# A change to a kernel

A Trainium2 kernel in raw Bass. Each change is traced through the code before it is run; then its result is given, and at the end why.

## The inputs

From the reference program:

~~~python
D_MODEL = 2048
BATCH = 1
SEQ = 256
DEPTH = 2
CHUNK = 64
EXPAND = 2
D_INNER = EXPAND * D_MODEL
HEAD_DIM = 128
N_HEADS = D_INNER // HEAD_DIM
N_LEFT_CHUNKS = 8
BAND = (N_LEFT_CHUNKS + 1) * CHUNK
REL_CLIP = 256
N_REL = 2 * REL_CLIP + 1
Q_BLOCK = 128
N_A_LAYERS = DEPTH // 2
N_B_LAYERS = DEPTH - N_A_LAYERS
EPS = 1e-6
NEG_INF = -1e30
N_META = 16
D_MIX = D_MODEL
CONV_W = D_MIX // 4
CONV_K = 31
HEAD_DIM_2 = 64
N_HEADS_2 = (D_MIX // 2) // HEAD_DIM_2
N_KV = 4
GROUP = N_HEADS_2 // N_KV
ATT_W = N_HEADS_2 * HEAD_DIM_2
KV_W = N_KV * HEAD_DIM_2
WINDOW = 128
BLOCK = 128
ROT_DIM = HEAD_DIM_2 // 4
ROPE_THETA = 500000.0
LRU_W = D_MIX // 4
LRU_HEADS = 8
LRU_HEAD_DIM = LRU_W // LRU_HEADS
LRU_CONV_K = 4
LRU_C = 8.0
IN_WIDTHS = (CONV_W, CONV_W, CONV_W,
             ATT_W, KV_W, KV_W, ATT_W,
             LRU_W, LRU_W)
IN_TOTAL = sum(IN_WIDTHS)
OUT_IN = CONV_W + ATT_W + LRU_W
LN_EPS = 1e-5
DEEPNORM_ALPHA = (2.0 * DEPTH) ** 0.25
NEG_INF_2 = -1e30
def setup_inputs(seed=0):
    out = dict(first_inputs(seed))
    for name, value in second_inputs(seed + 1).items():
        if name != "x":
            out[name + "_2"] = value
    return out
def setup_inputs(seed=0):
    import zlib
    import numpy as np
    out = dict(_drawn_inputs(seed))
    spreads = {}
    factors = {'a_norm': 8.0,
     'a_rel_bias': 8.0,
     'kv_norm': 8.0,
     'f_w': 2.912,
     'b_norm': 8.0,
     'final_norm': 2.888,
     'ln_in_g_2': 2.863,
     'conv_dw_b_2': 8.0,
     'conv_ln_g_2': 52.633,
     'conv_ln_b_2': 52.553,
     'conv_pw_b_2': 38.531,
     'attn_sinks_2': 48.367,
     'lru_conv_b_2': 8.0,
     'lru_ba_2': 200.0,
     'lru_bx_2': 64.0,
     'ln_in_b_2': 4.008}
    for name, (base, spread) in spreads.items():
        noise = np.random.default_rng([zlib.crc32(name.encode()), seed]).standard_normal(out[name].shape)
        drawn = base * np.exp(spread * noise) if base else spread * noise
        out[name] = __import__('jax').numpy.asarray(drawn.astype(out[name].dtype))
    for name, factor in factors.items():
        out[name] = (out[name] * factor).astype(out[name].dtype)
    return out
~~~

## The kernel

This version passes the check below. Parts that the changes do not touch are left out, as marked.

~~~python
from contextlib import ExitStack
import concourse.bass as bass
from concourse import mybir
import itertools
import numpy as np
F32 = mybir.dt.float32
F32R = mybir.dt.float32r
ALU = mybir.AluOpType
ACT = mybir.ActivationFunctionType
AX_X = mybir.AxisListType.X
P = 128
D = 2048
KT = D // P
S = 256
# ... lines 15 to 20 left out
PIECES = 4
# ... lines 22 to 33 left out
UNIT0 = {"A": 0, "B": UNITS_ATT + UNITS_OUT}
OUTPUT0 = {"A": 0, "B": UNITS_ATT + OUT_N}
# ... lines 36 to 42 left out
CT = 4
# ... lines 44 to 119 left out
        self.engine, self.sem, self.base, self.done = engine, sem, 0, 0
# ... lines 121 to 126 left out
VECTORS = ["a_norm", "b_norm", "kv_norm", "final_norm", "ln_in_g_2", "ln_in_b_2"]
def part_of(w, s, shape):
    return w[:, s, 0:1, :] if shape == "tile" else w[:, s, :, 0:P]
def build_program(nc, io, const_at):
    with ExitStack() as ctx:
# ... lines 132 to 143 left out
        proj = ctx.enter_context(nc.psum_tensor("proj", [P, 4, 512], F32))
        ps_s = ctx.enter_context(nc.psum_tensor("ps_s", [P, 2, 512], F32))
        ps_t = ctx.enter_context(nc.psum_tensor("ps_t", [P, 2, 512], F32))
        cum_dram = nc.dram_tensor("cumulative_log_forget", (HEADS, S), F32).ap()
        ident, ones = consts[:, 0:P], consts[:, P:2 * P]
        x1 = x_res[:, :, META:T]
# ... lines 150 to 153 left out
        h_kv, h_q = gated[:, 0:KT], gated[:, KT:2 * KT]
# ... lines 155 to 168 left out
        masks = {"A": one.take(384), "B": one.take(384)}
# ... lines 170 to 175 left out
        before = p_t.rearrange("p a b -> p (a b)")
# ... lines 177 to 268 left out
        x_turned = sem("x_turned")
        x_copied = sem("x_copied")
        x_copied_act = sem("x_copied_act")
        vec_turned = sem("vec_turned")
        vec_copied = sem("vec_copied")
# ... lines 274 to 281 left out
        h_hi = sem("h_hi")
        h_split = sem("h_split")
# ... lines 284 to 401 left out
        row_var_ready = sem("row_var_ready")
        row_root_ready = sem("row_root_ready")
        out_ready = sem("out_ready")
        w_of = {
            "A": [io["a_w_in"][0][:, c * INNER:(c + 1) * INNER] for c in range(QKVG)],
            "B": [io["b_w_in"][0][:, 0:INNER], io["kv_w"][:, 0:INNER], io["kv_w"][:, INNER:2 * INNER],
                  io["b_w_in"][0][:, INNER:2 * INNER]],
        }
        w_out_of = {"A": io["a_w_out"][0], "B": io["b_w_out"][0]}
        phases = ("A", "B")
        def gain(vector, k):
            column = VECTORS.index(vector) * KT + k
            return gains[:, column:column + 1]
        pair0 = {"A": 0, "B": PAIRS}
        spare_bank = 2 * ((OUTPUT_2 + LAYER_OUTPUTS * (DEPTH - 1) + O_OUT + OUT_N) % 2)
        SHIFT_BANKS = (((1, ps_t[:, 0, :]), (2, ps_t[:, 1, :]), (3, ps_s[:, 0, :])),
                       ((2, proj[:, spare_bank, :]), (3, proj[:, spare_bank + 1, :])))
        x_banks = [ps_t[:, 0, :], ps_t[:, 1, :], ps_s[:, 1, :], proj[:, 2, :], proj[:, 3, :], ps_s[:, 0, :], ps_t[:, 0, :], ps_t[:, 1, :]]
# ... lines 420 to 436 stand in the diff
                sp.dma_start(dst, c[:, at:at + n]).then_inc(consts_in, 16)
            load_unit(1, w_of["A"][1], 0, 0)
            sp.dma_start(fw, io["f_w"].rearrange("(k p) n -> p k n", p=P)).then_inc(consts_in, 16)
            sp.dma_start(fb, io["f_b"].rearrange("(a n) -> a n", a=1).to_broadcast([P, HEADS])).then_inc(consts_in, 16)
            def load_pair(phase, i, last, first=False):
                unit = UNIT0[phase] + QKVG * i
                n = pair0[phase] + i
                if first:
                    load_unit(unit + 2, w_of[phase][2], 0, i * UNIT_N)
                    sp.wait_ge(cum_copied, 1)
                    sp.dma_start(cum_dram, cum_row).then_inc(cum_stored, 16)
                    sp.wait_ge(cum_stored, 16)
                sp.wait_ge(bias_ready, n + 1)
                if phase == "A":
                    rb = io["a_rel_bias"]
                    src = bass.AP(rb.tensor, rb.offset + 2 * i * REL + (REL - 2 * S + P), [[1, P], [REL, 2], [1, S]])
                else:
                    src = bass.AP(cum_dram.tensor, 2 * i * S, [[0, P], [S, 2], [1, S]])
                sp.dma_start(bias_raw, src).then_inc(bias_landed, 16)
                for c in (3,) if first else (2, 3):
                    load_unit(unit + c, w_of[phase][c], 0, i * UNIT_N)
                if not last:
                    for c in (0, 1):
                        load_unit(unit + QKVG + c, w_of[phase][c], 0, (i + 1) * UNIT_N)
            for phase in phases:
                if phase == "B":
                    for c in (0, 1):
                        load_unit(UNIT0[phase] + c, w_of[phase][c], 0, 0)
# ... lines 465 to 468 left out
                with sp.Fori(0, OUT_N) as j:
                    for half in range(2):
                        load_unit(UNIT0[phase] + UNITS_ATT + 2 * j + half, w_out_of[phase], half * D, j * UNIT_N)
# ... lines 472 to 486 left out
            def rows_of(w, chunk, column):
                rows = w[chunk * PK * P:(chunk + 1) * PK * P, column:column + UNIT_N]
# ... lines 489 to 508 left out
            for l in range(DEPTH):
                w_in, w_out = io["w_in_2"][l], io["w_out_2"][l]
                for unit, column in enumerate(UNIT_COLUMNS):
                    for chunk in range(PIECES):
# ... lines 513 to 521 left out
                        load_piece(rows_of(w_in, chunk, column))
# ... lines 523 to 546 left out
        def _(pool):
            pool.wait_ge(consts_in, 16 * 5)
            for phase in phases:
                if phase == "B":
                    pool.wait_ge(cum_copied, 1)
                with pool.Fori(0, PAIRS) as i:
# ... lines 553 to 559 left out
                    if phase == "A":
# ... lines 561 to 585 left out
        def _(act):
            act.sem_inc(s_added, 1)
            act.sem_inc(o_2_taken, 1)
            def split_hi(unit, s):
                piece = unit * PIECES + s
                act.wait_ge(raw_landed[s], 16 * unit + 16)
                act.wait_ge(pieces_used, piece + 1)
                act.activation(w_hi[:, s], w_raw[:, s], ACT.Copy).then_inc(hi_ready, 1)
# ... lines 594 to 604 left out
                act.activation(norm_root, norm_mean, ACT.Sqrt).then_inc(root_ready, 1)
            def h_his(vector, dst, pairs):
                for pair_of_tiles in pairs:
                    for k in (2 * pair_of_tiles, 2 * pair_of_tiles + 1):
                        m = act.activation(dst[:, k, 0:S], x1[:, k, :], ACT.Identity, scale=gain(vector, k))
                    m.then_inc(h_hi, 1)
            c = io["shape_constants"]
            at, n = const_at["ident"]
            assert const_at["ones"] == (at + n, P)
            act.dma_start(consts[:, 0:2 * P], c[:, at:at + 2 * P]).then_inc(early_in, 16)
            act.dma_start(vec_rows[0:len(VECTORS) * KT, :], io["norm_rows"]).then_inc(early_in, 16)
            act.wait_ge(early_in, 16 * 2)
            act.activation(norm_spare[0:len(VECTORS) * KT, 0:1], vec_rows[0:len(VECTORS) * KT, 0:1], ACT.Copy)
            def copy_x(j):
                act.wait_ge(x_turned, j + 1)
                act.activation(x1[:, 2 * j:2 * j + 2, :], x_banks[j].rearrange("p (k s) -> p k s", k=2), ACT.Copy)\
                   .then_inc(x_copied_act, 1)
            def first_square(j):
# ... lines 623 to 640 stand in the diff
            act.activation(fw_hi, fw, ACT.Copy).then_inc(fw_hi_ready, 1)
            def gated_hi(og0, c):
                act.wait_ge(og_done, og0 + 2 * c + 3)
                act.activation(gated[:, 4 * c:4 * c + 4, 0:S], og[:, 4 * c:4 * c + 4, :], ACT.Copy).then_inc(og_hi, 1)
            def pair(phase, i, last, first=False):
                n = pair0[phase] + i
                unit = UNIT0[phase] + QKVG * i
                output = OUTPUT0[phase] + QKVG * i
                for s in range(PIECES):
                    split_hi(unit + 2, s)
                    if first and phase == "A" and s == 2:
                        root_of(0)
                copy_half(unit + 1, output + 1, 1)
                for s in range(PIECES):
                    split_hi(unit + 3, s)
                act.wait_ge(proj_free, output + 4)
                if first:
                    act.wait_ge(rstd_ready, phases.index(phase) + 1)
# ... lines 659 to 661 left out
                split_hi(unit + 4, 0)
                if last:
                    gated_hi(pair0[phase], 1)
                split_hi(unit + 4, 1)
# ... lines 666 to 670 left out
                split_hi(unit + 4, 2)
                if last:
                    gated_hi(pair0[phase], 2)
                split_hi(unit + 4, 3)
# ... lines 675 to 681 left out
                if not last:
                    for s in range(PIECES):
                        split_hi(unit + 5, s)
# ... lines 685 to 691 left out
            def raw_his(l, pairs):
                dst = raws[l][0]
                for pair_of_tiles in pairs:
                    for k in (2 * pair_of_tiles, 2 * pair_of_tiles + 1):
                        if l == 0:
                            m = act.activation(dst[:, k, META:T], x1[:, k, :], ACT.Identity, scale=raw_gain[:, k:k + 1])
                        else:
                            m = act.activation(dst[:, k, 0:T], x_res[:, k, :], ACT.Identity, scale=vecs[:, l - 1, k:k + 1])
                    m.then_inc(raw_hi_ready, 1)
            for phase in phases:
                r = phases.index(phase)
                if phase == "B":
                    h_his("b_norm", h_q, range(0, 3))
                    act.wait_ge(z_rows_done, 1)
                    act.activation(z_rows, ps_s[0:2 * HEADS, 0, :], ACT.Copy).then_inc(z_rows_copied, 1)
                    h_his("b_norm", h_q, range(3, 4))
                    root_of(r)
                    h_his("b_norm", h_q, range(4, 8))
                    split_hi(UNIT0[phase] + 1, 0)
                    split_hi(UNIT0[phase] + 1, 1)
                    act.wait_ge(gate_exp_in, 1)
                    act.activation(gate_t, gate_u, ACT.Exp, scale=-1.0).then_inc(gate_exp, 1)
                    split_hi(UNIT0[phase] + 1, 2)
                    split_hi(UNIT0[phase] + 1, 3)
# ... lines 716 to 722 left out
                for c in range(8):
                    if 1 <= c < 5:
                        gated_hi(og0, c + 3)
                    split_hi(unit + 1 + c // 4, c % 4)
                def out_update(phase, j, bank, last=False):
# ... lines 728 to 734 left out
                    if last:
                        if phase == "A":
                            h_his("kv_norm", h_kv, (7,))
                        else:
                            raw_his(0, (7,))
                    act.activation(squares, x1[:, bass.ds(2 * j, 2), :], ACT.Square).then_inc(squared, 1)
                out_update(phase, 0, 0)
                with act.Fori(0, (OUT_N - 2) // 2) as m:
                    for jj in range(2):
                        j = 2 * m + 1 + jj
                        u = unit + 2 * j
                        for half in range(2):
                            for s in range(PIECES):
                                split_hi(u + 1 + half, s)
# ... lines 749 to 751 left out
                for s in range(PIECES):
                    split_hi(u + 1, s)
# ... lines 754 to 756 left out
                for s in range(PIECES):
                    pairs = (2 * s, 2 * s + 1) if s < 3 else (6,)
                    if phase == "A":
                        h_his("kv_norm", h_kv, pairs)
                    else:
                        raw_his(0, pairs)
                    split_hi(u + 2, s)
# ... lines 764 to 772 left out
            for l in range(DEPTH):
# ... lines 774 to 800 left out
                def affine(c):
                    act.wait_ge(ln_scaled, 4 * l + c + 1)
                    for k in range(4 * c, 4 * c + 4):
                        m = act.activation(x_res[:, k, :], x_res[:, k, :], ACT.Identity, scale=gain_in[:, k:k + 1],
# ... lines 805 to 855 left out
                def shift_kv(which, dst):
                    act.wait_ge(kv_fixed, 2 * l + which + 1)
                    for t in range(2):
                        m = act.activation(dst[:, t, :], dst[:, t, :], ACT.Identity, bias=raw_sides[:, U_K + which, t, 1:2])
# ... lines 860 to 868 left out
                for t in range(CT):
                    m = act.activation(val[:, t, :], val[:, t, :], ACT.Identity, bias=raw_sides[:, t // 2, t % 2, 1:2])
# ... lines 871 to 873 left out
                for t in range(CT):
                    b = VEC["conv_dw_b"] + t
                    m = act.activation(conv[:, t, live], c_pad[:, t, live], ACT.Identity, scale=tap_columns[:, l, t:t + 1],
# ... lines 877 to 932 left out
                def take_recurrent(t):
# ... lines 934 to 938 left out
                    for n, dst in ((0, lru_r), (1, lru_i)):
                        column = CT * n + t
                        m = act.activation(dst[:, t, :], banks[:, n, 0:T], ACT.Tanh, scale=0.5,
                                           bias=half_gate_b[:, l, column:column + 1])
# ... lines 943 to 954 left out
                for i in range(PAIRS_2):
# ... lines 956 to 964 left out
                    if i == 2:
# ... lines 966 to 968 left out
                        for t in range(CT):
                            b = VEC["lru_conv_b"] + t
                            m = act.activation(rc[:, t, :], r_pad[:, t, 0:T], ACT.Identity, scale=vec[:, w + t:w + t + 1],
# ... lines 972 to 1041 left out
                for t in range(CT):
                    m = act.activation(conv[:, t, live], conv[:, t, live], ACT.Identity, scale=half_ln[:, l, 0, t:t + 1],
# ... lines 1044 to 1060 left out
                for half in range(2):
                    act.wait_ge(pieces_used, p0 + N_PW + half + 1 + PIECES)
                    banks = (ps_t, ps_s)[half]
                    for e in range(2):
                        t = 2 * half + e
                        b = VEC["conv_pw_b"] + t
                        m = act.activation(conv[:, t, live], banks[:, e, live], ACT.Identity, bias=vec[:, b:b + 1])
# ... lines 1068 to 1124 left out
        def _(pe):
            pe.sem_inc(pieces_used, PIECES)
            def multiply(unit, bank, rhs, first=True, last=True, chunk_wait=None, summed=False):
                for s in range(PIECES):
# ... lines 1129 to 1131 left out
                    for kk in range(PK):
                        k = s * PK + kk
                        for t in range(2):
                            cols = slice(t * P, (t + 1) * P)
                            end = k == KT - 1
                            if summed:
                                out = proj[:, 2 * bank + t, 0:S]
                                pe.matmul(out, w_hi[:, s, kk, cols], rhs[:, k, 0:S], start=first and k == 0, stop=False)
                                pe.matmul(out, w_hi[:, s, kk, cols], rhs[:, k, S:512], start=False, stop=False)
                            else:
                                pe.matmul(proj[:, 2 * bank + t, :], w_hi[:, s, kk, cols], rhs[:, k, :],
                                          start=first and k == 0, stop=False)
                            m = pe.matmul(proj[:, 2 * bank + t, 0:S], w_lo[:, s, kk, cols], rhs[:, k, 0:S],
                                          start=False, stop=last and end)
                    m.then_inc(pieces_used, 1)
            def multiply_values(unit, bank, operand_kv):
                for s in range(PIECES):
                    pe.wait_ge(pieces_split, unit * PIECES + s + 1 + PIECES)
                    for kk in range(PK):
                        k = s * PK + kk
                        for t in range(2):
                            hi = operand_kv[:, k, t * P:(t + 1) * P]
                            lo = operand_kv[:, k, S + t * P:S + (t + 1) * P]
                            pe.matmul(proj[:, 2 * bank + t, :], hi, w_both[:, s, kk].rearrange("p a n -> p (a n)"),
                                      start=k == 0, stop=False)
                            m = pe.matmul(proj[:, 2 * bank + t, 0:UNIT_N], lo, w_hi[:, s, kk, :], start=False, stop=k == KT - 1)
                    m.then_inc(pieces_used, 1)
            def norm_sum(n, ready):
                pe.wait_ge(sumsq_ready, ready)
                pe.matmul(ps_t[:, 0, 0:S], ones, sumsq[:, 0, :], start=True, stop=False)
                m = pe.matmul(ps_t[:, 0, 0:S], ones, sumsq[:, 1, :], start=False, stop=True)
                if n < 2:
                    for t in range(2):
                        for a in range(2):
                            m = pe.matmul(ps_t[:, 1, t:t + 1], sumsq[:, a, t * P:(t + 1) * P], ones[:, 0:1],
                                          start=a == 0, stop=a == 1)
                m.then_inc(norm_summed, 1)
            pe.wait_ge(early_in, 16 * 2)
            pe.transpose(ps_s[:, 0, 0:len(VECTORS) * KT], vec_rows[0:len(VECTORS) * KT, :],
                         ident[0:len(VECTORS) * KT, 0:len(VECTORS) * KT]).then_inc(vec_turned, 1)
            for j in range(KT // 2):
                if j % 2 == 0:
                    pe.wait_ge(x_landed[j // 2], 16)
                if j == 5:
# ... lines 1176 to 1181 stand in the diff
                        m = pe.transpose(x_banks[j][:, kk * S + t * P:kk * S + (t + 1) * P],
                                         x_in[:, t, k * P:(k + 1) * P], ident)
                m.then_inc(x_turned, 1)
            def pair(phase, i, last, first=False):
                n = pair0[phase] + i
                unit = UNIT0[phase] + QKVG * i
                output = OUTPUT0[phase] + QKVG * i
                other = h_q if phase == "A" else h_kv
# ... lines 1190 to 1197 stand in the diff
                if first and phase == "A":
                    norm_sum(0, 8)
                pe.wait_ge(proj_free, output + 3)
                multiply_values(unit + 2, 0, other)
                pe.wait_ge(scaled, 3 * n + 2)
                pe.wait_ge(og_done, n + 1)
                for h in range(2):
                    pe.matmul(ps_s[:, h, 0:P], q_t[:, h, 0:P], k_t[:, h, 0:P], start=True, stop=True)
                    m = pe.matmul(ps_s[:, h, P:384], q_t[:, h, P:S], k_t[:, h, :], start=True, stop=True)
                m.then_inc(scores_done, 1)
                multiply(unit + 3, 1, h_q)
                pe.wait_ge(p_ready, n + 1)
                for h in range(2):
                    for c in range(3):
                        m = pe.transpose(ps_t[:, h, c * P:(c + 1) * P], scores[:, h, (0, P, 2 * P)[c]:(0, P, 2 * P)[c] + P], ident)
                m.then_inc(turned, 1)
                if not last:
                    pe.wait_ge(proj_free, output + 5)
                    multiply(unit + 4, 0, h_q)
# ... lines 1217 to 1223 left out
            def gates():
                pe.wait_ge(fw_split, 1)
                for k in range(KT):
                    if k % 2 == 0:
                        pe.wait_ge(h_split, KT // 2 + k // 2 + 1)
# ... lines 1229 to 1260 left out
            for phase in phases:
# ... lines 1262 to 1264 left out
                h0 = 0 if phase == "A" else KT
                pe.wait_ge(proj_free, OUTPUT0[phase] + 1)
                def first_wait(s):
# ... lines 1268 to 1271 left out
                    pe.wait_ge(h_split, h0 + 2 * s + 2)
                multiply(UNIT0[phase], 0, h_q, chunk_wait=first_wait)
# ... lines 1274 to 1295 left out
            def products(out, s, kk, cols, hi, lo, first, last):
                pe.matmul(out, w_hi[:, s, kk, cols], hi, start=first, stop=False)
                pe.matmul(out, w_hi[:, s, kk, cols], lo, start=False, stop=False)
                return pe.matmul(out, w_lo[:, s, kk, cols], hi, start=False, stop=last)
# ... lines 1300 to 1304 left out
            def multiply_piece(banks, operand_2, chunk, first, last, cols, halfway=None, counted=True):
                s = next_split()
                for kk in range(PK):
                    if kk == PK // 2 and halfway is not None:
                        halfway()
                    k = chunk * PK + kk
                    for t in range(2):
                        m = products(banks[:, t, cols], s, kk, slice(t * P, (t + 1) * P), operand_2[0][:, k, cols],
                                     operand_2[1][:, k, cols], first and kk == 0, last and kk == PK - 1)
                if counted:
                    m.then_inc(pieces_used, 1)
            for l in range(DEPTH):
# ... lines 1317 to 1320 left out
                def pieces(output, operand_2, chunks, cols=live, halfway=None, counted=True):
# ... lines 1322 to 1339 left out
                for chunk in range(PIECES):
                    pe.wait_ge(raw_split, OUT_N * l + 2 * chunk + 2)
                    pieces(0, raw, (chunk,), slice(0, RAW_T))
                    if chunk == 1:
                        mean_sums()
                pieces(1, raw, (0, 1, 2, 3), slice(0, RAW_T))
                pieces(2, raw, (0, 1, 2), slice(0, RAW_T))
                square_sums()
                pieces(2, raw, (3,), slice(0, RAW_T))
                for unit in range(3, RAW_UNITS):
                    pieces(unit, raw, (0, 1, 2, 3), slice(0, RAW_T))
# ... lines 1351 to 1363 left out
                for chunk in range(PIECES):
                    pe.wait_ge(in_split, 4 * l + chunk + 1)
                    pieces(U_Q, norm, (chunk,))
                pieces(U_Q + 1, norm, (0, 1, 2, 3))
                pieces(U_Q + 2, norm, (0,))
                turn_values()
                pieces(U_Q + 2, norm, (1,))
                double_meta_values()
                pieces(U_Q + 2, norm, (2, 3))
                pieces(U_Q + 3, norm, (0, 1, 2, 3))
# ... lines 1374 to 1422 left out
                def recurrent_gates():
# ... lines 1424 to 1428 left out
                    for t in range(CT):
# ... lines 1430 to 1432 left out
                        if t == 3:
                            pieces(U_PAIR + 6, norm, (3,), counted=False)
# ... lines 1435 to 1441 left out
                for i in range(PAIRS_2):
# ... lines 1443 to 1446 left out
                    pieces(unit, norm, (0,), cols)
                    if i == 0:
                        score(0)
                        pieces(unit, norm, (1, 2, 3), cols)
# ... lines 1451 to 1459 left out
                    pieces(unit, norm, (1,), cols, halfway=lambda: turn_meta_probabilities(i - 1))
                    head_values(i - 1)
                    pieces(unit, norm, (2,), cols)
# ... lines 1463 to 1470 left out
                    pieces(unit, norm, (3,), cols)
                pe.wait_ge(c_mean_ready, l + 1)
                pieces(U_CGATE, norm, (0,))
                turn_probabilities(7)
                pieces(U_CGATE, norm, (1,), halfway=lambda: turn_meta_probabilities(7))
                head_values(7)
                pieces(U_CGATE, norm, (2, 3))
                pieces(U_CGATE + 1, norm, (0, 1, 2, 3))
                def token_pieces(output, groups):
                    bank = 2 * ((o0 + output) % 2)
                    for group in groups:
# ... lines 1482 to 1484 left out
                        for kk in range(PK):
                            k = group * PK + kk
                            for t in range(2):
                                tokens = slice(META + t * P, META + (t + 1) * P)
                                pe.matmul(proj[:, bank + t, :], y[0][:, k, tokens], w_both[:, s, kk].rearrange("p a n -> p (a n)"),
                                          start=k == 0, stop=False)
                                m = pe.matmul(proj[:, bank + t, 0:UNIT_N], y[1][:, k, tokens], w_hi[:, s, kk, :],
                                              start=False, stop=k == KT - 1)
                        m.then_inc(pieces_used, 1)
                def turn_residual(c):
# ... lines 1495 to 1497 left out
                    for kk in range(4):
                        for t in range(2):
                            m = pe.transpose((ps_t, ps_s)[c % 2][:, t, kk * P:(kk + 1) * P],
                                             x_res[:, 4 * c + kk, META + t * P:META + (t + 1) * P], ident)
                    m.then_inc(residual_turned, 1)
                def project(output, groups):
                    if l + 1 < DEPTH:
                        pieces(output, y, groups)
# ... lines 1506 to 1513 left out
                for banks in (ps_t, ps_s):
                    s = next_split()
                    for e in range(2):
                        for kk in range(CT):
                            m = products(banks[:, e, live], s, kk, slice(e * P, (e + 1) * P), y[0][:, 12 + kk, live],
                                         y[1][:, 12 + kk, live], kk == 0, kk == CT - 1)
# ... lines 1520 to 1540 left out
                if l + 1 == DEPTH:
# ... lines 1542 to 1545 left out
                    for t in range(2):
                        tokens = slice(META + t * P, META + (t + 1) * P)
                        for group in range(PIECES):
# ... lines 1549 to 1551 left out
                            for kk in range(PK):
                                k = group * PK + kk
                                out = proj[:, bank + t, 0:UNIT_N]
                                pe.matmul(out, y[0][:, k, tokens], w_hi[:, s, kk, :], start=k == 0, stop=False)
                                pe.matmul(out, y[0][:, k, tokens], w_lo[:, s, kk, :], start=False, stop=False)
                                m = pe.matmul(out, y[1][:, k, tokens], w_hi[:, s, kk, :], start=False, stop=k == KT - 1)
# ... lines 1558 to 1565 left out
        def _(dve):
# ... lines 1567 to 1571 left out
            def split_lo(unit, s):
                dve.wait_ge(hi_ready, unit * PIECES + s + 1)
                dve.tensor_tensor(w_lo[:, s], w_raw[:, s], w_hi[:, s].bitcast(F32), ALU.subtract).then_inc(pieces_split, 1)
# ... lines 1575 to 1597 left out
                dve.wait_ge(norm_summed, n + 1)
                m = dve.tensor_scalar(norm_mean[:, 0:S], ps_t[:, 0, 0:S], 1.0 / D, EPS, ALU.mult, ALU.add)
                if n < 2:
                    m = dve.tensor_scalar(norm_mean[:, S:S + 2], ps_t[:, 1, 0:2], 1.0 / D, EPS, ALU.mult, ALU.add)
                m.then_inc(mean_ready, 1)
            def reciprocal_of_root(n):
                dve.wait_ge(root_ready, n + 1)
                step(dve.reciprocal(norm_rstd, norm_root))
                refine(norm_rstd, norm_mean, norm_spare).then_inc(rstd_ready, 1)
                dve.wait_ge(rstd_ready, n + 1)
            def h_los(first, vector, dst, pairs):
                for pair_of_tiles in pairs:
                    dve.wait_ge(h_hi, first + pair_of_tiles + 1)
                    for k in (2 * pair_of_tiles, 2 * pair_of_tiles + 1):
                        m = dve.scalar_tensor_tensor(dst[:, k, S:512], x1[:, k, :], gain(vector, k),
                                                     dst[:, k, 0:S].bitcast(F32), ALU.mult, ALU.subtract)
                    m.then_inc(h_split, 1)
            step(dve.memset(sumsq, 0.0))
# ... lines 1616 to 1637 stand in the diff
                dve.wait_ge(og_hi, 8 * r + c + 1)
                chunk = slice(4 * c, 4 * c + 4)
                dve.tensor_tensor(gated[:, chunk, S:512], og[:, chunk, :], gated[:, chunk, 0:S].bitcast(F32), ALU.subtract)\
                   .then_inc(og_split, 1)
            dve.wait_ge(fw_hi_ready, 1)
            dve.tensor_tensor(fw_lo, fw, fw_hi.bitcast(F32), ALU.subtract).then_inc(fw_split, 1)
            def pair(phase, i, last, first=False):
                n = pair0[phase] + i
                unit = UNIT0[phase] + QKVG * i
                output = OUTPUT0[phase] + QKVG * i
                for s in range(PIECES):
                    split_lo(unit + 2, s)
                    if first and phase == "A" and s == 2:
                        mean_squares(0)
                        reciprocal_of_root(0)
                        dve.wait_ge(proj_free, output + 3)
                        scale_by_rstd(q_t, SCALE)
                take_scaled(output + 1, 1, k_t)
                for s in range(PIECES):
                    split_lo(unit + 3, s)
# ... lines 1658 to 1663 left out
                split_lo(unit + 4, 0)
# ... lines 1665 to 1669 left out
                split_lo(unit + 4, 1)
# ... lines 1671 to 1679 left out
                split_lo(unit + 4, 2)
                if last:
                    gated_lo(phases.index(phase), 2)
                split_lo(unit + 4, 3)
# ... lines 1684 to 1686 left out
                if not last:
                    split_lo(unit + 5, 0)
                dve.wait_ge(tanh_done, n + 1)
                dve.scalar_tensor_tensor(tanh_g, tanh_g, 1.0, g_t, ALU.add, ALU.mult).then_inc(silu_ready, 1)
                if not last:
                    for s in range(1, PIECES):
                        split_lo(unit + 5, s)
# ... lines 1694 to 1721 left out
            def raw_parts_los(l):
                dve.wait_ge(raw_parts_hi, l + 1)
                hi, lo = raws[l]
                dve.tensor_tensor(lo[:, :, T:RAW_T], raw_columns, hi[:, :, T:RAW_T].bitcast(F32), ALU.subtract)
                if l == 0:
                    dve.tensor_tensor(lo[:, :, 0:META], raw_meta, hi[:, :, 0:META].bitcast(F32), ALU.subtract)
            def raw_los(l, pairs):
                hi, lo = raws[l]
                for pair_of_tiles in pairs:
                    dve.wait_ge(raw_hi_ready, OUT_N * l + pair_of_tiles + 1)
                    for k in (2 * pair_of_tiles, 2 * pair_of_tiles + 1):
                        if l == 0:
                            m = dve.scalar_tensor_tensor(lo[:, k, META:T], x1[:, k, :], raw_gain[:, k:k + 1],
                                                         hi[:, k, META:T].bitcast(F32), ALU.mult, ALU.subtract)
                        else:
                            m = dve.scalar_tensor_tensor(lo[:, k, 0:T], x_res[:, k, :], vecs[:, l - 1, k:k + 1],
                                                         hi[:, k, 0:T].bitcast(F32), ALU.mult, ALU.subtract)
# ... lines 1739 to 1761 left out
            for phase in phases:
                r = phases.index(phase)
                if phase == "B":
                    h_los(KT // 2, "kv_norm", h_kv, (7,))
                    split_lo(UNIT0[phase], 3)
                    dve.wait_ge(squared, 8 * (r + 1))
                    dve.tensor_tensor(sumsq, sumsq, squares, ALU.add).then_inc(sumsq_ready, 1)
                    h_los(KT, "b_norm", h_q, range(0, 3))
                    mean_squares(r)
                    h_los(KT, "b_norm", h_q, range(3, 4))
                    reciprocal_of_root(r)
                    h_los(KT, "b_norm", h_q, range(4, 8))
                    split_lo(UNIT0[phase] + 1, 0)
                    split_lo(UNIT0[phase] + 1, 1)
                    forget_gates()
                    split_lo(UNIT0[phase] + 1, 2)
                    split_lo(UNIT0[phase] + 1, 3)
# ... lines 1779 to 1787 left out
                for c in range(8):
                    if 1 <= c < 5:
                        gated_lo(r, c + 3)
                    split_lo(unit + 1 + c // 4, c % 4)
                    if c == 0:
                        gate_heads(pair0[phase] + PAIRS - 1, 2 * (PAIRS - 1))
                def out_update(j, bank, last=False):
                    output = OUTPUT0[phase] + UNITS_ATT + j
                    xs = x1[:, bass.ds(2 * j, 2), :]
# ... lines 1797 to 1806 left out
                    if phase == "B":
# ... lines 1808 to 1811 left out
                        for t in range(2):
                            column = VECTORS.index("final_norm") * KT + 2 * j + t
                            m = dve.scalar_tensor_tensor(ln_sums[:, t:t + 1, META:T], x1[:, bass.ds(2 * j + t, 1), :],
                                                         gains[:, bass.ds(column, 1)], ln_sums[:, t:t + 1, META:T],
# ... lines 1816 to 1829 left out
                with dve.Fori(0, (OUT_N - 2) // 2) as m:
                    for jj in range(2):
                        j = 2 * m + 1 + jj
                        u = unit + 2 * j
                        for half in range(2):
                            for s in range(PIECES):
                                split_lo(u + 1 + half, s)
# ... lines 1837 to 1839 left out
                for s in range(PIECES):
                    split_lo(u + 1, s)
# ... lines 1842 to 1844 left out
                for s in range(PIECES):
                    pairs = (2 * s, 2 * s + 1) if s < 3 else (6,)
                    if phase == "A":
                        h_los(KT // 2, "kv_norm", h_kv, pairs)
                    else:
                        raw_los(0, pairs)
                    if s < 3:
                        split_lo(u + 2, s)
                out_update(j, 1, last=True)
                if phase == "B":
                    split_lo(u + 2, 3)
            dve.wait_ge(squared, 24)
            dve.tensor_tensor(sumsq, sumsq, squares, ALU.add).then_inc(sumsq_ready, 1)
            def over(row, n):
                return row.unsqueeze(1).to_broadcast([P, n, row.shape[-1]])
            next_lo = itertools.count(PIECE_2 + PIECES)
            def lo(count):
                for _ in range(count):
                    p = next(next_lo)
# ... lines 1864 to 1870 stand in the diff
                vec = vecs[:, l, :]
                (in_hi, in_lo), (y_hi, y_lo) = norms[l], ys[l]
                live = slice(0 if l + 1 < DEPTH else META, T)
                def centre(c):
                    if l == 0:
                        if c == 0:
                            dve.tensor_tensor(x_res[:, :, 0:META], x_res[:, :, 0:META],
                                              ln_mu[:, 0:META].unsqueeze(1).to_broadcast([P, KT, META]), ALU.subtract)
                        for k in range(4 * c, 4 * c + 4):
                            m = dve.scalar_tensor_tensor(x1[:, k, :], x1[:, k, :], gain("final_norm", k), ln_mu[:, META:T],
                                                         ALU.mult, ALU.subtract)
                    else:
                        chunk = x_res[:, 4 * c:4 * c + 4, :]
                        m = dve.tensor_tensor(chunk, chunk, over(ln_mu, 4), ALU.subtract)
                    m.then_inc(centred, 1)
                def add_squares(n):
                    dve.wait_ge(ln_squared, 4 * l + n + 2)
                    if n:
# ... lines 1889 to 1893 left out
                def in_lo_of(c):
                    rows = slice(4 * c, 4 * c + 4)
                    dve.wait_ge(in_hi_ready, 4 * l + c + 1)
                    dve.tensor_tensor(in_lo[:, rows, 0:T], x_res[:, rows, :], in_hi[:, rows, 0:T].bitcast(F32), ALU.subtract)\
# ... lines 1898 to 2003 left out
                def add_taps(count):
                    for tap in range(taps_done[0], taps_done[0] + count):
                        dve.wait_ge(conv_tap, TAPS * l + tap)
                        for t in range(CT):
                            m = dve.scalar_tensor_tensor(conv[:, t, live], c_pad[:, t, live.start + tap:T + tap],
                                                         tap_columns[:, l, CT * tap + t:CT * tap + t + 1],
                                                         conv[:, t, live], ALU.mult, ALU.add)
                        m.then_inc(conv_tap, 1)
                    taps_done[0] += count
# ... lines 2013 to 2019 left out
                lo(1)
                dve.wait_ge(proj_free, o0 + U_V + 3)
                fix(v_raw, U_V, kv_fixed)
                lo(2)
                rotate(0, k_raw, 1.0, slice(0, T))
                add_taps(1)
                lo(2)
                add_taps(1)
                lo(1)
                copy_values()
                lo(1)
                spread_meta_values()
                add_taps(TAPS_DURING[0] - 2)
                lo(1)
                rotate_queries(0)
                lo(1)
                add_taps(TAPS_DURING[1])
# ... lines 2037 to 2043 stand in the diff
                    by_head = s2.rearrange("p c h -> p h c")
                    meta_by_head = sms[i % 2][0:META].rearrange("p c h -> p h c")
                    dve.tensor_tensor(by_head[:, :, 0:144], mask_2[:, 0:144].unsqueeze(1).to_broadcast([P, 2, 144]),
                                      ps_s[:, :, 0:144], ALU.subtract)
                    m = dve.tensor_tensor(by_head[:, :, 146:418], mask_2[:, 144:416].unsqueeze(1).to_broadcast([P, 2, T]),
                                          ps_s[:, :, 144:416], ALU.subtract)
                    if l + 1 < DEPTH:
                        m = dve.tensor_tensor(meta_by_head[:, :, 0:META],
                                              mask_2[0:META, META:2 * META].unsqueeze(1).to_broadcast([META, 2, META]),
                                              ps_s[0:META, :, 416:432], ALU.subtract)
                    step(m)
                    dve.wait_ge(sinks_in, n + 1)
                    dve.tensor_reduce(neg_max[:, 0, :], by_head[:, :, 0:145], AX_X, ALU.min)
                    m = dve.tensor_reduce(neg_max[:, 1, :], by_head[:, :, 145:418], AX_X, ALU.min)
                    if l + 1 < DEPTH:
                        m = dve.tensor_reduce(neg_max[0:META, 2, :], meta_by_head, AX_X, ALU.min)
                    m.then_inc(neg_max_ready, 1)
                def recurrent_taps(tap):
                    w = VEC["lru_conv_w"] + CT * tap
                    dve.wait_ge(rc_tap, 4 * l + tap)
                    for t in range(CT):
                        m = dve.scalar_tensor_tensor(rc[:, t, :], r_pad[:, t, tap:tap + T], vec[:, w + t:w + t + 1], rc[:, t, :],
                                                     ALU.mult, ALU.add)
                    m.then_inc(rc_tap, 1)
                def y_lo_of(count, src, rows, cols=live):
                    dve.wait_ge(y_hi_ready, 7 * l + count)
                    return dve.tensor_tensor(y_lo[:, rows, cols], src[:, :, cols], y_hi[:, rows, cols].bitcast(F32), ALU.subtract)\
                              .then_inc(y_split, 1)
                conv_sums = proj[:, 2 * ((o0 + U_PAIR + 6) % 2) + 1, live]
                def silu_of(count, dst, half):
                    dve.wait_ge(gate_tanh, 5 * l + count)
# ... lines 2075 to 2086 stand in the diff
                        dve.tensor_tensor(conv[:, :, live], conv[:, :, live], over(c_mu[:, live], CT), ALU.subtract).then_inc(c_centred, 1)
                        dve.wait_ge(lru_taken, CT * l + 4)
                        dve.wait_ge(rc_tap, 4 * l + 4)
                        dve.scalar_tensor_tensor(lru_i, lru_i, 1.0, rc, ALU.add, ALU.mult).then_inc(lru_ix, 1)
                    dve.wait_ge(exp_2_done, PAIRS_2 * l + i + 1)
                    m = dve.reciprocal(sums_2[:, 0:2, :], sums_2[:, 0:2, :])
                    if l + 1 < DEPTH:
                        m = dve.reciprocal(sums_2[0:META, 2, :], sums_2[0:META, 2, :])
                    m.then_inc(recip_2_ready, 1)
                    lo(1)
                    if 2 <= i < 5:
                        recurrent_taps(i - 1)
                    if i < 2:
                        rotate_queries(2 + i)
                    if i == 6:
                        silu_of(1, r_gates, r_gates)
                    if i == 5:
                        y_lo_of(1, rc, slice(8, 12), slice(0, T))
# ... lines 2105 to 2111 left out
                    add_taps(max(0, taps_now - 1))
# ... lines 2113 to 2223 left out
            def row_mean(t):
# ... lines 2225 to 2231 left out
                step(dve.tensor_scalar(chunk_off[:, t, :], chunk_mean[:, t, :], minus_mean[:, at], None, ALU.subtract))
# ... lines 2233 to 2309 left out
~~~

## The check

Each version is built for the chip and then run in the instruction-level simulator with its race detector on. The run must end, and the outputs must be finite and agree with the reference within bounds. A version can fail by a data race, a semaphore race, a deadlock, NaN or inf, wrong values, a read of memory that it has not written, or a refusal by the build. The simulator fills memory that was never written with NaN and refuses most reads of bytes that still belong to an earlier tile. The race detector takes semaphore waits and drains, with what follows from them, as order. Queue order serves between TensorE's matmuls and transposes, except in the row-tile case below; on another engine it does not order a compute instruction's write after an earlier compute instruction's read, whatever the distance. It also counts as data races, when nothing orders them, two engines on one PSUM bank and 32-partition quadrant, reads included; two matmuls from different row tiles of one tiling mode into one bank and quadrant; and two Pool instructions in which different Q7 cores both read or both write the same 16 partitions, the cores being counted from each operand's start partition. A wait on an engine's compute instruction covers its earlier compute instructions. Most reads of SBUF or PSUM bytes last written under another tensor's name are refused, padding included.

## Change 1, to the kernel above

~~~diff
--- before.py
+++ after.py
@@ -420,17 +420,22 @@
         block = ctx.enter_context(nc.Block())
         @block.sync
         def _(sp):
-            def load_unit(unit, w, row0, column):
-                for s in range(PIECES):
+            def load_unit(unit, w, row0, column, pieces=range(PIECES)):
+                for s in pieces:
                     sp.wait_ge(pieces_split, unit * PIECES + s + 1)
                     rows = w[row0 + s * PK * P:row0 + (s + 1) * PK * P, :]
                     src = rows.rearrange("(k p) n -> p k n", p=P)[:, :, bass.ds(column, UNIT_N)]
                     sp.dma_start(w_raw[:, s], src).then_inc(raw_landed[s], 16)
-            for c in range(4):
+            def load_x(c):
                 columns = slice(c * D // 4, (c + 1) * D // 4)
                 sp.dma_start(x_in[:, :, columns], io["x"][0, :, columns].rearrange("(t p) n -> p t n", p=P))\
                   .then_inc(x_landed[c], 16)
-            load_unit(0, w_of["A"][0], 0, 0)
+            load_x(0)
+            load_x(1)
+            load_unit(0, w_of["A"][0], 0, 0, (0,))
+            load_x(2)
+            load_x(3)
+            load_unit(0, w_of["A"][0], 0, 0, (1, 2, 3))
             c = io["shape_constants"]
             for dst, name in ((tri, "tri"), (masks["A"], "mask_a"), (masks["B"], "mask_b")):
                 at, n = const_at[name]
@@ -623,18 +628,33 @@
                 if j >= 2:
                     act.wait_ge(sumsq_ready, j - 1)
                 act.activation(first_squares[j % 2], x1[:, 2 * j:2 * j + 2, :], ACT.Square).then_inc(squared, 1)
+            def h_his_of_turned(j):
+                act.wait_ge(x_turned, j + 1)
+                for kk in range(2):
+                    m = act.activation(h_q[:, 2 * j + kk, 0:S], x_banks[j][:, kk * S:(kk + 1) * S], ACT.Identity,
+                                       scale=gain("a_norm", 2 * j + kk))
+                m.then_inc(h_hi, 1)
+            act.wait_ge(vec_copied, 1)
             for s in range(PIECES):
-                copy_x(2 * s + 1)
+                h_his_of_turned(2 * s)
                 if s == 0:
-                    act.wait_ge(vec_copied, 1)
-                act.wait_ge(x_copied, s + 1)
-                h_his("a_norm", h_q, (2 * s,))
+                    copy_x(1)
+                    split_hi(0, 0)
+                h_his_of_turned(2 * s + 1)
+                if s >= 1:
+                    split_hi(0, s)
+            act.wait_ge(h_split, 4)
+            copy_x(3)
+            split_hi(1, 0)
+            act.wait_ge(h_split, 8)
+            copy_x(5)
+            copy_x(7)
+            for s in range(PIECES):
+                if s >= 1:
+                    split_hi(1, s)
+                act.wait_ge(x_copied, (1, 3, 3, 4)[s])
+                first_square(2 * s)
                 act.wait_ge(x_copied_act, s + 1)
-                h_his("a_norm", h_q, (2 * s + 1,))
-                split_hi(0, s)
-            for s in range(PIECES):
-                split_hi(1, s)
-                first_square(2 * s)
                 first_square(2 * s + 1)
             copy_half(UNIT0["A"], OUTPUT0["A"], 0)
             act.wait_ge(consts_in, 16 * 5)
@@ -1176,6 +1196,7 @@
                     pe.wait_ge(vec_copied, 1)
                 if j >= 6:
                     pe.wait_ge((x_copied, x_copied_act)[j % 2], 1)
+                    pe.wait_ge(h_split, j - 5)
                 for kk in range(2):
                     for t in range(2):
                         k = 2 * j + kk
@@ -1190,8 +1211,8 @@
                 pe.wait_ge(proj_free, output + 2)
                 def first_wait(s):
                     if phase == "A" and s == 0:
-                        pe.wait_ge(x_copied, KT // 4)
-                        pe.wait_ge(x_copied_act, KT // 4)
+                        pe.wait_ge(x_copied, 2)
+                        pe.wait_ge(x_copied_act, 2)
                     if phase == "B" and s == 2:
                         running_sums()
                 multiply(unit + 1, 1, other, chunk_wait=first_wait if first else None)
@@ -1616,22 +1637,36 @@
             dve.wait_ge(vec_turned, 1)
             dve.tensor_copy(gains[:], ps_s[:, 0, 0:len(VECTORS) * KT]).then_inc(vec_copied, 1)
             dve.wait_ge(vec_copied, 1)
+            def copy_x(j):
+                dve.wait_ge(x_turned, j + 1)
+                dve.tensor_copy(x1[:, 2 * j:2 * j + 2, :], x_banks[j].rearrange("p (k s) -> p k s", k=2)).then_inc(x_copied, 1)
+            def h_los_of_turned(j):
+                dve.wait_ge(h_hi, j + 1)
+                for kk in range(2):
+                    k = 2 * j + kk
+                    m = dve.scalar_tensor_tensor(h_q[:, k, S:512], x_banks[j][:, kk * S:(kk + 1) * S], gain("a_norm", k),
+                                                 h_q[:, k, 0:S].bitcast(F32), ALU.mult, ALU.subtract)
+                m.then_inc(h_split, 1)
             for s in range(PIECES):
-                dve.wait_ge(x_turned, 2 * s + 1)
-                dve.tensor_copy(x1[:, 4 * s:4 * s + 2, :], x_banks[2 * s].rearrange("p (k s) -> p k s", k=2))\
-                   .then_inc(x_copied, 1)
+                h_los_of_turned(2 * s)
+                if s == 0:
+                    copy_x(0)
+                    split_lo(0, 0)
+                h_los_of_turned(2 * s + 1)
                 if s >= 1:
-                    h_los(0, "a_norm", h_q, (2 * s - 2, 2 * s - 1))
-                    split_lo(0, s - 1)
-            h_los(0, "a_norm", h_q, (KT // 2 - 2, KT // 2 - 1))
-            split_lo(0, 3)
+                    split_lo(0, s)
+            copy_x(4)
+            split_lo(1, 0)
+            copy_x(2)
+            copy_x(6)
             def first_sum(j):
                 dve.wait_ge(squared, j + 1)
                 if j >= 1:
                     dve.wait_ge(sumsq_ready, j)
                 dve.tensor_tensor(sumsq, sumsq, first_squares[j % 2], ALU.add).then_inc(sumsq_ready, 1)
             for s in range(PIECES):
-                split_lo(1, s)
+                if s >= 1:
+                    split_lo(1, s)
                 first_sum(2 * s)
                 first_sum(2 * s + 1)
             def gated_lo(r, c):
@@ -1864,7 +1899,7 @@
                     s = p % PIECES
                     dve.wait_ge(hi_ready, p + 1)
                     dve.tensor_tensor(w_lo[:, s], w_raw[:, s], w_hi[:, s].bitcast(F32), ALU.subtract).then_inc(pieces_split, 1)
-            TAPS_DURING = (3, 4, 3, 3, 3, 3, 3, 3, 2, 3, 0)
+            TAPS_DURING = (3, 4, 3, 3, 3, 3, 3, 4, 4, 0)
             for l in range(DEPTH):
                 p0 = PIECE_2 + LAYER_PIECES * l
                 o0 = OUTPUT_2 + LAYER_OUTPUTS * l
@@ -2037,7 +2072,6 @@
                 lo(1)
                 rotate_queries(1)
                 lo(3)
-                add_taps(TAPS_DURING[2])
                 def score_maxima(i):
                     n = PAIRS_2 * l + i
                     dve.wait_ge(scores_2_done, n + 1)
@@ -2075,12 +2109,9 @@
                     dve.scalar_tensor_tensor(dst[:, :, live], gate_tanh_of[count - 1][:, :, live], 1.0, half[:, :, live], ALU.add, ALU.mult).then_inc(gate_used, 1)
                     dve.wait_ge(gate_used, 5 * l + count)
                 for i in range(PAIRS_2):
-                    if i == 0:
-                        lo(1)
                     score_maxima(i)
-                    if i >= 1:
-                        lo(1)
-                    taps_now = TAPS_DURING[3 + i]
+                    lo(1)
+                    taps_now = TAPS_DURING[2 + i]
                     add_taps(min(1, taps_now))
                     if i == 7:
                         dve.wait_ge(c_mu_ready, l + 1)
~~~

### Trace

1. Hunks in order.
- SP: `load_unit` gains `pieces`. Piece 0 of unit 0 is issued between `load_x(1)` and `load_x(2)`. Touches `x_landed[c]`, `raw_landed[s]`, `pieces_split`.
- ACT: `h_his_of_turned(j)` reads `x_banks[j]` in PSUM instead of `x1`. `copy_x(1,3,5,7)` move. New waits on `h_split` 4 and 8 and on `x_copied` (1,3,3,4).
- PE transposes: j≥6 also waits `h_split` ≥ j−5.
- PE `first_wait`: the `x_copied` and `x_copied_act` waits drop from 4 to 2.
- DVE: `h_los_of_turned(j)` reads PSUM. Copy order becomes 0, 4, 2, 6. `split_lo(1, 0)` moves earlier.
- `TAPS_DURING` goes from 11 entries to 10.
- `add_taps(TAPS_DURING[2])` is removed.
- Pair loop: `lo(1)` always follows `score_maxima(i)`, and the index becomes `2 + i`.

2. Streams written out, with H = `h_his_of_turned` and L = `h_los_of_turned`.
ACT: H0, copy1, hi(0,0), H1, H2, H3, hi(0,1), H4, H5, hi(0,2), H6, H7, hi(0,3), wait `h_split` 4, copy3, hi(1,0), wait `h_split` 8, copy5, copy7.
DVE: L0, copy0, lo(0,0), L1, L2, L3, lo(0,1), L4, L5, lo(0,2), L6, L7, lo(0,3), copy4, lo(1,0), copy2, copy6.
Banks for j=0..7: ps_t0, ps_t1, ps_s1, proj2, proj3, ps_s0, ps_t0, ps_t1. `h_hi` = j+1 after Hj and `h_split` = j+1 after Lj.

3. Can ACT and DVE read one bank at once? The Trainium skill, PSUM — Partial Sum Buffer, states that two readers on one bank and quadrant collide.
- j=0: H0, then `dve.wait_ge(h_hi, 1)` precedes L0 and copy0.
- j=1: copy1 precedes H1 on ACT, so `h_hi` ≥ 2 before L1 covers both reads.
- j=2, 4, 6: ACT's only read is Hj. Lj waits on it, and the DVE copy comes after that wait.
- j=3: L3 raises `h_split` to 4, and copy3 sits behind `act.wait_ge(h_split, 4)`.
- j=5, 7: both copies sit behind `act.wait_ge(h_split, 8)`.
- H6 on ps_t0 waits `x_turned` 7, which PE posts only after `x_copied` 1 and `h_split` 1. H7 follows `h_split` 2 in the same way.
Every pairing of the two readers has a semaphore between them.

4. Does PE overwrite a bank still being read?
- j=5 onto ps_s0 keeps `pe.wait_ge(vec_copied, 1)`.
- j=6 onto ps_t0: readers H0, L0, copy0. `x_copied` 1 is copy0, and `h_split` 1 is L0, which waited for H0.
- j=7 onto ps_t1: `x_copied_act` 1 is copy1, and `h_split` 2 is L1, which waited for H1.
- `multiply(unit + 1, 1, ...)` writes proj2 and proj3. `x_copied` 2 is copy4, covering L3 and L4 as earlier DVE work. `x_copied_act` 2 is copy3, covering H3 and H4. The lowered counts name exactly the two copies out of these banks.
- `norm_sum(0, 8)` writes ps_t0 and ps_t1 after `sumsq_ready` 8. That is `first_sum(7)`, behind copy6 on DVE, and it waited `squared` 8, behind copy7 on ACT.
- The score matmuls into `ps_s` follow that same wait on PE, which also covers copy2 and copy5.
All five banks are released before their next write.

5. Who writes `x1` before `first_square` reads it? `x_copied` counts 1, 2, 3, 4 mean pairs 0, 4, 2, 6. s=0 needs pair 0 and waits 1. s=1 needs pair 2 and waits 3. s=2 needs pair 4 (count 2) and waits 3. s=3 needs pair 6 and waits 4. `x_copied_act` counts are pairs 1, 3, 5, 7, matching `s + 1`. The table (1,3,3,4) fits the new order.

6. Operands. Lj takes one PSUM tensor, a pointer scalar from `gains` and one SBUF tensor, within the limit of one PSUM tensor input. Shapes are [128, 256], with columns kk·256 inside a 512-column bank. Both engines wait `vec_copied` before reading `gains`. Lj reads `h_q[:, k, 0:S]` after `h_hi` j+1. The values equal those formerly read through the fp32 copy in `x1`. The allocation of `x_in`, `gated` and `first_squares` is left out. No buffer is added.

7. Can the prologue deadlock? hi(0,0) needs `raw_landed[0]` 16 and `pieces_used` 1, which `pe.sem_inc(pieces_used, PIECES)` supplies. SP's wait on `pieces_split` ≥ 1 now stands before `load_x(2)`. The opening DVE lines are left out, but `multiply_values` waits with a `+ PIECES` offset, consistent with an initial credit of 4.
- L1 follows lo(0,0), which needs hi(0,0), issued before H1.
- PE j=7 needs `h_split` 2 and H1 needs only `x_turned` 2. H6 and H7 then proceed.
- hi(1,0) needs `pieces_used` 5 (PE piece 0 after `h_split` 2 and lo(0,0)) and `raw_landed[0]` 32 (SP after `pieces_split` 5).
- lo(1,0) needs `hi_ready` 5. ACT reaches hi(1,0) after `h_split` 4, before its wait for 8.
- `first_square(2)` needs copy2, behind lo(1,0), and `sumsq_ready` 1.
- hi(1,1..3) need `pieces_used` 6..8, from unit 0 alone.
No cycle forms. Each semaphore keeps one producer, and the totals stay at `x_copied` 4, `x_copied_act` 4, `h_hi` 8, `h_split` 8.

8. Tap counts. Old: 3+4+3+3+3+3+3+3+2+3+0 = 30. New: 3+4+3+3+3+3+3+4+4+0 = 30, which is CONV_K − 1. With `PAIRS_2` taken as 8 from `turn_probabilities(7)`, the index `2 + i` ends at 9, the last entry. Trips: i=0 has 3, i=5 has 4, i=6 has 4, i=7 has 0. The last tap still falls in trip 6, split as `min(1, 4)` plus `max(0, 3)`. The removed call carried only its own `conv_tap` waits, and `taps_done` keeps that chain consecutive.

9. The moved `lo(1)` at i=0. The count per trip is unchanged, so the piece numbering holds. The question is whether `score(0)` depends on that split. PE runs `pieces(unit, norm, (0,), cols)` and then `score(0)`, and `score_maxima(0)` waits `scores_2_done`. If the moved split were chunk 0 of that unit, DVE and PE would block each other.
The printed calls from line 2020 add to 1+2+2+1+1+1+1+1+3 = 13. The earlier calls are left out, so the piece number cannot be formed. For i≥1 the state at `score_maxima(i)` is as before. No `score` call for i≥1 is printed. If it follows chunk 0, as at i=0, DVE already runs at least one piece ahead at each `score_maxima`, and the same lead serves i=0. The printed lines show no cycle, but they do not fully close the question.

10. Weighing. The prologue's PSUM readers, overwrites and counts each close on a printed wait. The riskiest new access is the unit-1 multiply into proj2 and proj3, closed by `pe.wait_ge(x_copied, 2)` and `pe.wait_ge(x_copied_act, 2)` under the new copy order. What stays open is, first, a possible deadlock from the delayed split in step 9, and second, aliasing in allocations left out. Neither is shown by the printed code, so this version is expected to pass.

Verdict before the run: it passes the check (chance of passing: 72 in 100).

### Result

The version passed the check.

## Why change 1 passed

A near version failed with a data race:

~~~text
PsumBankConflict: PSUM bank conflict (core 0): Activation READ(ps_t) and the earlier DVE READ(ps_t) both use PSUM bank 6, partitions 0-31, and nothing orders them: the earlier instruction is DVE instruction #3 and engine Activation is only synchronized with DVE instructions through #2.
Prior Instruction I-13605 : DVE TensorCopy wait:S[x_turned]>=1 out=[dt.float32@x_res_set+16:[[4352, 128], [272, 2], [1, 256]]] in=[dt.float32@ps_t_set:[[1024, 128], [1, 512]]]  update:S[x_copied]++1
[cut]
~~~

From that version to this one:

~~~diff
--- before.py
+++ after.py
@@ -639,12 +639,13 @@
                 h_his_of_turned(2 * s)
                 if s == 0:
+                    copy_x(1)
                     split_hi(0, 0)
                 h_his_of_turned(2 * s + 1)
-                if s == 0:
-                    copy_x(1)
-                else:
+                if s >= 1:
                     split_hi(0, s)
+            act.wait_ge(h_split, 4)
             copy_x(3)
             split_hi(1, 0)
+            act.wait_ge(h_split, 8)
             copy_x(5)
             copy_x(7)
@@ -1647,8 +1648,8 @@
                                                  h_q[:, k, 0:S].bitcast(F32), ALU.mult, ALU.subtract)
                 m.then_inc(h_split, 1)
-            copy_x(0)
             for s in range(PIECES):
                 h_los_of_turned(2 * s)
                 if s == 0:
+                    copy_x(0)
                     split_lo(0, 0)
                 h_los_of_turned(2 * s + 1)
~~~

The change makes ACT and DVE read the same `x_banks[j]`. The deciding rule comes from the Trainium skill, PSUM — Partial Sum Buffer: two engines on one bank and quadrant collide, reads included. The message agrees: "Activation READ(ps_t) and the earlier DVE READ(ps_t)".

In the near version DVE's `copy_x(0)` stood before the loop. I-13605, the TensorCopy out of `ps_t` that increments `x_copied`, waited only `x_turned` ≥ 1. The ACT instruction is not printed; it is likely the first activation of `h_his_of_turned(0)`, released by the same count, with ACT ordered only after `vec_copied`. Here `copy_x(0)` follows `h_los_of_turned(0)`, whose `dve.wait_ge(h_hi, j + 1)` covers ACT's reads. In the earlier kernel each turned pair in `x_banks[j]` had one reading engine, DVE for even j and ACT for odd j.

ACT's copies have the mirrored risk (not run). `copy_x(1)` now precedes `h_his_of_turned(1)`, so `h_hi` ≥ 2 covers it. `act.wait_ge(h_split, 4)` puts `copy_x(3)` after `h_los_of_turned(3)`, and `act.wait_ge(h_split, 8)` does the same for `copy_x(5)` and `copy_x(7)`. The pass is a simulator result; the chip was not run.

The trace in hindsight. The forecast was right. Step 3 decided it: it paired both readers of each bank and named the waits that the near version lacked or that its copies did not stand behind. Step 4 says "All five banks are released"; `x_banks` holds six distinct banks (two each of `ps_t`, `ps_s` and `proj`), and the step's bullets cover all six. Step 6 rested on left-out allocations. Step 7 inferred the `pieces_split` credit of 4 from an offset. Step 8 took `PAIRS_2` as 8 from `turn_probabilities(7)`. Step 9 rested on unprinted `score` calls. The result settles, for the simulator, both open doubts: the delayed `lo(1)` does not deadlock, and no aliasing was reported.

To carry over. When a change gives a PSUM bank a second reading engine, list every ACT and DVE read of that bank, copies included, and find a semaphore wait between each cross-engine pair. A shared wait on the producer's count, such as `x_turned`, orders neither reader against the other.
